# A change to a kernel

A Trainium2 kernel in Tile for eight cores. Each change is traced through the code before it is run; then its result is given, and at the end why.

## The inputs

From the reference program:

~~~python
D_MODEL = 1024
BATCH = 1
SEQ = 512
DEPTH = 2
CHUNK = 64
N_A_LAYERS = DEPTH // 2
N_B_LAYERS = DEPTH - N_A_LAYERS
EPS = 1e-6
RET_HEADS = 4
RET_DK = D_MODEL // RET_HEADS
RET_DV = 2 * RET_DK
RET_QK = RET_HEADS * RET_DK
RET_V = RET_HEADS * RET_DV
RET_IN = 2 * RET_QK + 2 * RET_V
ROPE_BASE = 10000.0
DIFF_HEAD_DIM = 64
DIFF_HEADS = D_MODEL // (2 * DIFF_HEAD_DIM)
DIFF_QK = DIFF_HEADS * 2 * DIFF_HEAD_DIM
DIFF_V = DIFF_HEADS * 2 * DIFF_HEAD_DIM
Q_BLOCK = 128
N_GROUPS = 4
EXPERTS_PER_GROUP = 4
N_EXPERTS = N_GROUPS * EXPERTS_PER_GROUP
TOP_K_IN_GROUP = 2
EXPERT_HIDDEN = D_MODEL
ROUTE_BLOCK = 128
kernel_name = 'yoco_retention_diffattn_hmoe_adaln'
_drawn_inputs = setup_float32
def setup_float32(seed: int = 0) -> dict:
    key = jax.random.key(0)
    ks = jax.random.split(key, 32)
    f32 = jnp.float32
    D = D_MODEL
    def nrm(k, shape, fan_in):
        return jax.random.normal(k, shape, f32) * (fan_in ** -0.5)
    def gain(k, shape):
        return 1.0 + 0.02 * jax.random.normal(k, shape, f32)
    def small(k, shape):
        return 0.01 * jax.random.normal(k, shape, f32)
    return {
        'x': jax.random.normal(ks[0], (BATCH, SEQ, D), f32),
        'c': jax.random.normal(ks[1], (BATCH, D), f32),
        'ada_w': nrm(ks[2], (DEPTH, D, 6 * D), D),
        'ada_b': small(ks[3], (DEPTH, 6 * D)),
        'norm_mix': gain(ks[4], (DEPTH, D)),
        'norm_ffn': gain(ks[5], (DEPTH, D)),
        'ret_w_in': nrm(ks[6], (N_A_LAYERS, D, RET_IN), D),
        'ret_gn': gain(ks[7], (N_A_LAYERS, RET_V)),
        'ret_w_out': nrm(ks[8], (N_A_LAYERS, RET_V, D), RET_V),
        'kv_ada_w': nrm(ks[9], (D, 2 * D), D),
        'kv_ada_b': small(ks[10], (2 * D,)),
        'kv_norm': gain(ks[11], (D,)),
        'kv_w': nrm(ks[12], (D, DIFF_QK + DIFF_V), D),
        'k_norm': gain(ks[13], (DIFF_HEAD_DIM,)),
        'diff_w_q': nrm(ks[14], (N_B_LAYERS, D, DIFF_QK), D),
        'q_norm': gain(ks[15], (N_B_LAYERS, DIFF_HEAD_DIM)),
        'diff_lam': 0.1 * jax.random.normal(ks[16], (N_B_LAYERS, 4, DIFF_HEAD_DIM), f32),
        'diff_subln': gain(ks[17], (N_B_LAYERS, 2 * DIFF_HEAD_DIM)),
        'diff_w_out': nrm(ks[18], (N_B_LAYERS, DIFF_V, D), DIFF_V),
        'moe_w_group': nrm(ks[19], (DEPTH, D, N_GROUPS), D),
        'moe_b_group': small(ks[20], (DEPTH, N_GROUPS)),
        'moe_w_expert': nrm(ks[21], (DEPTH, D, N_EXPERTS), D),
        'moe_b_expert': small(ks[22], (DEPTH, N_EXPERTS)),
        'moe_w1': nrm(ks[23], (DEPTH, N_EXPERTS, D, EXPERT_HIDDEN), D),
        'moe_w3': nrm(ks[24], (DEPTH, N_EXPERTS, D, EXPERT_HIDDEN), D),
        'moe_w2': nrm(ks[25], (DEPTH, N_EXPERTS, EXPERT_HIDDEN, D), EXPERT_HIDDEN),
    }
def setup_float32(seed=0):
    import zlib
    import numpy as np
    out = dict(_drawn_inputs(seed))
    spreads = {}
    factors = {'kv_ada_b': 3.821,
     'kv_norm': 6.432,
     'k_norm': 6.265,
     'q_norm': 8.0,
     'diff_lam': 2.876,
     'diff_subln': 4.726,
     'moe_b_group': 3.62,
     'moe_b_expert': 3.964}
    for name, (base, spread) in spreads.items():
        noise = np.random.default_rng([zlib.crc32(name.encode()), seed]).standard_normal(out[name].shape)
        drawn = base * np.exp(spread * noise) if base else spread * noise
        out[name] = jnp.asarray(drawn.astype(out[name].dtype))
    for name, factor in factors.items():
        out[name] = (out[name] * factor).astype(out[name].dtype)
    return out
def setup_inputs():
    return {k: jnp.asarray(v).astype(jnp.bfloat16) for k, v in setup_float32(0).items()}
~~~

## The kernel

This version passes the check below. Parts that the changes do not touch are left out, as marked.

~~~python
import math
import numpy as np
from concourse import mybir
import concourse.bass as bass
from concourse.kernels.custom_comms import mesh
G = [list(range(8))]
F32 = mybir.dt.float32
F16 = mybir.dt.float16
BF = mybir.dt.bfloat16
ALU = mybir.AluOpType
ACT = mybir.ActivationFunctionType
AX = mybir.AxisListType
EPS = 1e-6
D = 1024
T = 512
LI = 0.8 - 0.6 * math.exp(-0.3)
def input_shard_spec():
    return {}
def _tables():
    half = 128
    inv = (np.float32(1.0) / (np.float32(10000.0) ** (np.arange(half, dtype=np.float32) / np.float32(half)))).astype(np.float32)
    ang = (np.arange(T, dtype=np.float32)[None, :] * inv[:, None]).astype(np.float32)
# ... lines 23 to 31 left out
def kernel(tc, ins, outs):
# ... lines 33 to 41 left out
    fold_np = np.tile(np.eye(64, dtype=np.float32), (2, 2)) / np.float32(D)
# ... lines 43 to 45 left out
    itab = np.concatenate([np.tile(np.arange(1, 513), (128, 1)), np.tile(np.eye(16), (8, 1))], axis=1).astype(np.float16)
# ... lines 47 to 53 left out
    V, S, PE, GP, SY = nc.vector, nc.scalar, nc.tensor, nc.gpsimd, nc.sync
    from contextlib import ExitStack
    es = ExitStack()
    K = es.enter_context(tc.sbuf_pool(name="K", bufs=1))
    DR = es.enter_context(tc.tile_pool(name="DR", bufs=1, space=bass.MemoryType.DRAM))
    def gate(t, dep):
        n = dep.shape[0]
        GP.tensor_copy(t[0:n, 0:8:2, 0:1], dep.unsqueeze(2))
    crow = K.tile([8, 128], BF, name="crow")
    SY.dma_start(out=crow[:], in_=ins["c"][0].rearrange("(k p) -> k p", p=128))
    id32 = K.tile([128, 128], F32, name="id32")
    S.dma_start(out=id32[:], in_=id_d[:, :])
    W = {}
    WN = ["w1a", "w3a", "w1b", "w3b", "w2a", "w2b"]
    def wtile(nm, l):
        W[nm] = K.tile([128, 8, D], BF, name=nm + l, tag=nm)
        return W[nm]
    vh = pid & 1
    def wload(nm, l):
        src = ins["moe_" + nm[:2]]
        t = W[nm][:].rearrange("p k f -> p (k f)").rearrange("p (g f) -> p g f", g=2)
        for gg in range(2):
            e = head + 4 * (gg + (2 if nm[2] == "b" else 0))
            for q in range(2):
                if nm[1] == "2":
                    SY.dma_start(out=t[:, gg, 2048 * q:2048 * q + 2048].rearrange("p (k f) -> p k f", k=2),
                                 in_=src[l, bass.ds(e, 1), bass.ds(vh * 512 + 256 * q, 256), :].rearrange("a (k p) f -> p (a k) f", p=128))
                else:
                    SY.dma_start(out=t[:, gg, 2048 * q:2048 * q + 2048].rearrange("p (k f) -> p k f", k=4),
                                 in_=src[l, bass.ds(e, 1), 512 * q:512 * q + 512, bass.ds(vh * 512, 512)].rearrange("a (k p) f -> p (a k) f", p=128))
# ... lines 84 to 90 left out
    wq, wk, wv, wg = (E1f[:, i * 2048:(i + 1) * 2048].rearrange("p (k f) -> p k f", k=8) for i in range(4))
# ... lines 92 to 96 left out
    bA = K.tile([2, 128], BF, name="bA")
    SY.dma_start(out=bA[:], in_=ada_b[0:1, bass.ds(pid * 256, 256)].rearrange("a (j p) -> (a j) p", p=128))
    xs = K.tile([128, 4, D], BF, name="xs", tag="hk")
    for c in range(4):
        SY.dma_start(out=xs[:, c, :], in_=ins["x"][0, c * 128:(c + 1) * 128, :])
    nmr = K.tile([8, 128], BF, name="nmr")
    S.dma_start(out=nmr[:], in_=ins["norm_mix"][0].rearrange("(k p) -> k p", p=128))
# ... lines 104 to 106 left out
    R = T0cm.__enter__()
    E3 = K.tile([128, 8, T], F32, name="E3", tag="rbx")
    cos, sin, dec = E3[:, 4, :], E3[:, 5, :], E3[:, 6, :]
    id16 = K.tile([128, 128], F16, name="id16")
    V.tensor_copy(id16[:], id32[:])
    one1 = K.tile([1, 128], F32, name="one1")
    V.memset(one1[:], 1.0)
    mh = K.tile([128, 1], F32, name="mh")
    V.memset(mh[:], -0.5)
    epsc = K.tile([128, 1], F32, name="epsc")
    V.memset(epsc[:], EPS)
    ones32 = K.tile([128, 1], F32, name="ones32")
    V.memset(ones32[:], 1.0)
    wz = K.tile([128, 128], F16, name="wz")
    V.memset(wz[:], 0.0)
    SAB = K.tile([128, 240], F16, name="SAB")
    V.memset(SAB[:], 0.0)
    def warm(n, out, rhs):
        for _ in range(n):
            PE.matmul(out, wz[:], rhs, start=True, stop=True)
    onesb = K.tile([128, 128], BF, name="onesb")
    V.memset(onesb[:], 1.0)
    def rsq(t, n):
        V.tensor_scalar(t, t, 1.0 / n, EPS, ALU.mult, ALU.add)
        GP.tensor_tensor(t, t, mh[0:t.shape[0], :].to_broadcast(list(t.shape)), ALU.pow)
    xcur = K.tile([128, T], F32, name="xcur")
    I16 = mybir.dt.int16
    pouti = K.tile([128, 4, 1026], I16, name="pout")
    pout = pouti[:].bitcast(F16)
    def a2a(dst, src):
        mesh.tile_mesh_alltoall_device(tc, dst, src, "R (S p) c f -> S (R p) c f", sizes=dict(c=4, p=16), replica_groups=G)
    def a2a_y(dst, src):
        mesh.tile_mesh_alltoall_device(tc, dst, src, "R (S p) c f -> S (c p) R f", sizes=dict(c=4, p=16), replica_groups=G)
    def ag(dst, src):
        mesh.tile_mesh_allgather_device(tc, dst, src, "R (h p) f -> S (R p) h f", sizes=dict(h=8, p=16), replica_groups=G)
    def ag_w(dst, src):
        mesh.tile_mesh_allgather_device(tc, dst, src, "R (c p) f -> S (R p) c f", sizes=dict(c=4, p=16), replica_groups=G)
    def own_rstd(nm, x, junk, pf):
        ss = K.tile([128, 1], F32, name=nm)
        S.activation(junk, x, ACT.Square, accum_out=ss[:])
        PE.matmul(pf, fold32, ss[:], start=True, stop=True)
        V.tensor_scalar(ss[:], pf, EPS, None, ALU.add)
        GP.tensor_tensor(ss[:], ss[:], mh[:], ALU.pow)
        return ss
    CB = {}
    env_ = {}
    def rb_t(l, pt, st):
        sh = rows[("sh2", l)]
        for k in range(4):
            PE.transpose(pt[:, k * 128:(k + 1) * 128], sh[:, k * 128:(k + 1) * 128], id32[:])
        S.copy(st, pt)
    def rb_m(l, pl, st):
        wr32, br32 = RC[l]
        for k in range(8):
            o = 128 * (k % 4) + 64 * (k // 4)
            PE.matmul(pl, st[:, o:o + 64], wr32[:, k, :], start=(k == 0), stop=False)
        PE.matmul(pl, one1[:, 0:64], br32, start=False, stop=True)
        CB[l] = K.tile([64, 20], F32, name="cb%d" % l)
        S.copy(CB[l][:], pl)
    def ffn_in(l, x, pf, pt, pw_, rhs, copy):
        HB = K.tile([128, 3, T], F16, name="HB%d" % l, tag="hT")
        xa = HB[:, 0:2, :].rearrange("p a f -> p (a f)").bitcast(F32)
        hw = HB[:, 2, :]
        ss = K.tile([128, 1], F32, name="ssm%d" % l)
        jk = K.tile([128, T], F32, name="jkm%d" % l, tag="ac8")
        S.activation(jk[:], x, ACT.Square, accum_out=ss[:])
        V.tensor_tensor(xa, x, rows[("sc2", l)][:], ALU.mult)
# ... lines 174 to 178 left out
        hT32 = K.tile([128, 4, 128], F32, name="hT32%d" % l, tag="sh2x")
        S.copy(hT32[:].rearrange("p k t -> p (k t)"), pt)
        V.scalar_tensor_tensor(hw, xa, ss[:], rows[("sh2", l)][:], ALU.mult, ALU.add)
        hall = K.tile([128, 8, T], F16, name="hall%d" % l, tag="x16")
# ... lines 183 to 187 left out
        lg = K.tile([64, 20], F32, name="lg%d" % l)
# ... lines 189 to 193 left out
    cT = K.tile([128, 8, 2], F16, name="cT")
    x16 = K.tile([128, 4, D], F16, name="x16", tag="x16")
    hT = K.tile([128, 8, T], F16, name="hT", tag="hT")
    colA = K.tile([128, 16], F32, name="colA")
    nmT = K.tile([128, 8], F32, name="nmT")
    a1 = K.tile([128, 8], F32, name="a1")
    ada0 = DR.tile([8, 4, 128], F32, name="ada0")
    ada1 = DR.tile([8, 8, 128], F32, name="ada1")
    def ada(AP, wt, bt, nb, tg):
        pa = AP.tile([128, nb, 2], F32, name="pa", tag=tg)
        for j in range(nb):
            for k in range(8):
                PE.matmul(pa[:, j, :], wt[:, k, j * 128:(j + 1) * 128], cT[:, k, :], start=(k == 0), stop=(k == 7))
        ac = K.tile([128, nb], F32, name="ac%d" % nb)
        V.tensor_reduce(ac[:], pa[:], AX.X, ALU.add)
        pr = AP.tile([nb, 128], F32, name="pr", tag=tg)
        PE.transpose(pr[:], ac[:], id32[:])
        rw = (K if nb == 8 else R).tile([nb, 128], F32, name="rw%d" % nb)
        V.tensor_tensor(rw[:], pr[:], bt[:], ALU.add)
        return rw
    with tc.psum_pool(name="AP", bufs=1) as AP:
        ca = R.tile([8, 128], F32, name="ca")
        S.activation(ca[:], crow[:], ACT.Silu)
        pc = AP.tile([128, 8], F32, name="pc", tag="pc")
# ... lines 218 to 221 left out
        gA = R.tile([16, 128], F32, name="gA")
        mesh.tile_mesh_allgather_device(tc, gA[:], rA[:], "R j f -> S (R j) f", replica_groups=G)
        nm32 = R.tile([8, 128], F32, name="nm32")
        V.tensor_copy(nm32[:], nmr[:])
        pn = AP.tile([128, 8], F32, name="pn", tag="pc")
        PE.transpose(pn[:], nm32[:], id32[0:8, 0:8])
        V.tensor_copy(nmT[:], pn[:])
        ss = K.tile([128, 4], F32, name="ss")
        for c in range(4):
            jk = R.tile([128, D], F32, name="jk", tag=("sT", "o2")[c % 2])
# ... lines 232 to 237 left out
        pw0 = AP.tile([128, T], F32, name="pw0", tag="pa")
# ... lines 239 to 249 left out
        for k in range(8):
            if k % 2 == 0:
                pt2 = AP.tile([128, 2, T], F16, name="pt%d" % k)
# ... lines 253 to 255 left out
        pg = AP.tile([128, 16], F32, name="pg", tag="pc")
# ... lines 257 to 265 left out
        pwm = AP.tile([128, T], F32, name="pwm", tag="pa")
        warm(5, pwm[:], hT[:, 0, :])
    rows = {}
    def load_row(l, n, dep=None):
        i = ["g1", "sh2", "sc2", "g2"].index(n)
        if (n, l) in (("g1", 0), ("g2", 0), ("g2", 1)):
            t = K.tile([128, D], F32, name="%s_%d" % (n, l), tag="g")
            if dep is not None:
                GP.tensor_copy(t[:, 0:4], dep)
            if l == 0:
                SY.dma_start(out=t[:], in_=ada0[2 * i:2 * i + 2, :, :].rearrange("r j f -> (r j f)").partition_broadcast(128))
            else:
                b, e = (i + 2) * 8, (i + 3) * 8
                while b < e:
                    r, j = divmod(b, 6)
                    n_ = min(6 - j, e - b)
                    o = b - (i + 2) * 8
                    SY.dma_start(out=t[:, o * 128:(o + n_) * 128], in_=ada1[r, j:j + n_, :].rearrange("j f -> (j f)").partition_broadcast(128))
                    b += n_
            rows[(n, l)] = t
            return
        t = K.tile([128, T], F32, name="%s_%d" % (n, l), tag=n[0] if n[0] == "g" else n)
        for h in range(2):
            if l == 0:
                SY.dma_start(out=t[64 * h:64 * h + 64, :], in_=ada0[2 * i + h, :, :].rearrange("j f -> (j f)").partition_broadcast(64))
            else:
                s0 = b = (i + 2) * 8 + 4 * h
                while b < s0 + 4:
                    r, j = divmod(b, 6)
                    n_ = min(6 - j, s0 + 4 - b)
                    SY.dma_start(out=t[64 * h:64 * h + 64, (b - s0) * 128:(b - s0 + n_) * 128],
                                 in_=ada1[r, j:j + n_, :].rearrange("j f -> (j f)").partition_broadcast(64))
                    b += n_
        rows[(n, l)] = t
        if n == "sc2":
            nf = K.tile([128, T], BF, name="nf%d" % l, tag="nf")
            for h in range(2):
                SY.dma_start(out=nf[64 * h:64 * h + 64, :], in_=ins["norm_ffn"][l, 512 * h:512 * h + 512].partition_broadcast(64))
            GP.tensor_tensor(t[:], t[:], nf[:], ALU.mult)
            GP.tensor_tensor(t[:], t[:], nf[:], ALU.add)
# ... lines 306 to 315 left out
    bB0 = K.tile([4, 128], BF, name="bB0")
    SY.dma_start(out=bB0[:], in_=ada_b[0:1, bass.ds(pid * 512 + 2048, 512)].rearrange("a (j p) -> (a j) p", p=128))
    SY.dma_start(out=wg, in_=win[:, :, bass.ds(pid * 256 + 4096, 256)])
    gnr = K.tile([2, 128], BF, name="gnr")
# ... lines 320 to 322 left out
    bB1 = K.tile([8, 128], BF, name="bB1")
    SY.dma_start(out=bB1[0:6, :], in_=ada_b[1:2, bass.ds(pid * 768, 768)].rearrange("a (j p) -> (a j) p", p=128))
    SY.dma_start(out=bB1[6:8, :], in_=ins["kv_ada_b"][bass.ds(pid * 256, 256)].rearrange("(j p) -> j p", p=128))
    ct = K.tile([128, 780], F32, name="ct")
# ... lines 327 to 331 left out
    xo16 = R.tile([128, T], BF, name="xo16")
# ... lines 333 to 336 left out
    RC = {}
    def router_consts():
        wr = K.tile([128, 2, 8, 20], BF, name="wr")
        GP.tensor_copy(wr[0:16, 0, 0, 0:4], gA[:, 0:4])
        GP.tensor_copy(wr[0:16, 1, 0, 0:4], gA[:, 0:4])
        br = K.tile([1, 2, 20], BF, name="br")
# ... lines 343 to 345 left out
        SY.dma_start(out=br[:, :, 0:4], in_=ins["moe_b_group"][:, :].unsqueeze(0))
        SY.dma_start(out=br[:, :, 4:20], in_=ins["moe_b_expert"][:, :].unsqueeze(0))
        wr32 = K.tile([128, 2, 8, 20], F32, name="wr32")
        br32 = K.tile([1, 2, 20], F32, name="br32")
        for l in range(2):
            RC[l] = (wr32[:, l, :, :], br32[:, l, :])
        trib = K.tile([128, 128], BF, name="trib")
        def casts():
            GP.tensor_copy(wr32[:], wr[:])
            GP.tensor_copy(br32[:], br[:])
            GP.tensor_copy(trib[:], tri)
            V.tensor_copy(SAB[:, 112:128], ct[:, 772:780].bitcast(F16))
        RC["casts"] = casts
        sel = K.tile([128, 4], F16, name="sel")
# ... lines 360 to 362 left out
    def late_early_loads():
        for n in ("g1", "sh2", "sc2"):
            load_row(0, n)
        SY.dma_start(out=wB1[:, :, 0:768], in_=awv[1][:, :, bass.ds(pid * 768, 768)])
        SY.dma_start(out=wB1[:, :, 768:1024], in_=kvav[:, :, bass.ds(pid * 256, 256)])
        wtile("w1a", "0")
        gate(W["w1a"], gA[:, 0:4])
        wload("w1a", 0)
    with tc.psum_pool(name="RP", bufs=2) as RP:
        gn32 = R.tile([2, 128], F32, name="gn32")
        V.tensor_copy(gn32[:], gnr[:])
        pgn = RP.tile([128, 2], F32, name="pgn", tag="ss")
        PE.transpose(pgn[:], gn32[:], id32[0:2, 0:2])
        gnT = K.tile([128, 2], F32, name="gnT")
        V.tensor_copy(gnT[:], pgn[:])
        qk = {}
        for nm, w in (("q", wq), ("k", wk)):
            ps = []
            for j in range(2):
                p = RP.tile([128, T], F32, name="p%d" % j, tag="p%d" % j)
                for k in range(8):
                    PE.matmul(p[:], w[:, k, j * 128:(j + 1) * 128], hT[:, k, :], start=(k == 0), stop=(k == 7))
                ps.append(p)
            r = R.tile([128, 2, T], F16, name=nm + "r")
# ... lines 387 to 397 left out
        v16 = R.tile([128, 4, 256], F16, name="v16")
        for c in range(4):
            p = RP.tile([128, 256], F32, name="pv", tag="p%d" % (c % 2))
            for k in range(8):
                PE.matmul(p[:], hT[:, k, c * 128:(c + 1) * 128], wv[:, k, :], start=(k == 0), stop=(k == 7))
            S.copy(v16[:, c, :], p[:])
        gs = R.tile([128, 2, T], F16, name="gs")
        for j in range(2):
            p = RP.tile([128, T], F32, name="pgt", tag="p%d" % j)
            for k in range(8):
                PE.matmul(p[:], wg[:, k, j * 128:(j + 1) * 128], hT[:, k, :], start=(k == 0), stop=(k == 7))
            S.activation(gs[:, j, :], p[:], ACT.Silu)
        wog = R.tile([128, 2, D], F16, name="wog")
        for j in range(2):
            for hf in range(2):
                GP.tensor_tensor(wog[:, j, hf * 512:(hf + 1) * 512], wo[:, j, hf * 512:(hf + 1) * 512], rows[("g1", 0)][:, hf * 512:(hf + 1) * 512], ALU.mult)
        sT = R.tile([128, 4, T], F16, name="sT")
        for m in range(4):
            n = T - 128 * m
            p = RP.tile([128, T], F32, name="psc", tag="p2")
# ... lines 418 to 420 left out
        yT = R.tile([128, 2, T], F16, name="yT", tag="kr")
        o2 = R.tile([128, 2, T], BF, name="o2")
        for j in range(2):
            p = RP.tile([128, T], F32, name="po", tag="p%d" % j)
            for m in range(4):
                PE.matmul(p[:, m * 128:T], v16[:, m, j * 128:(j + 1) * 128], sT[:, m, 0:T - 128 * m], start=(m == 0), stop=(m == 3))
            S.activation(o2[:, j, :], p[:], ACT.Square)
            V.scalar_tensor_tensor(yT[:, j, :], p[:], gnT[:, j:j + 1], gs[:, j, :], ALU.mult, ALU.mult)
        pss = RP.tile([128, 4], F32, name="pss", tag="ss")
# ... lines 430 to 433 left out
        for c in range(4):
            for hf in range(2):
                p = RP.tile([128, T], F32, name="pw", tag="p%d" % hf)
# ... lines 437 to 440 left out
                else:
                    S.copy(pout[:, c, 512:1024], p[:])
        RC["casts"]()
        V.tensor_copy(xcur[:], xo16[:])
        rbi = K.tile([128, 4, 1026], I16, name="rb", tag="rbx")
# ... lines 446 to 448 left out
        pt_ = RP.tile([128, T], F32, name="ptb", tag="p2")
        pl_ = RP.tile([64, 20], F32, name="plb", tag="ss")
        st_ = R.tile([128, T], F32, name="stb", tag="sT")
        rb_t(0, pt_[:], st_[:])
        rb_m(0, pl_[:], st_[:])
        for nm in ("w3a",):
            gate(wtile(nm, "0"), rb[:, 0, 0:4])
            wload(nm, 0)
        load_row(0, "g2", rb[:, 0, 0:4])
        pwm = RP.tile([128, T], F32, name="pwm", tag="p2")
        pz = RP.tile([128, T], F32, name="pz", tag="p0")
        PE.matmul(pz[:], id32[:], xcur[:], start=True, stop=False)
        warm(5, pwm[:], pout[:, 3, 512:1024])
        sq = K.tile([128, 4], F32, name="sq")
        V.tensor_copy(sq[:].rearrange("p (r o) -> p r o", o=1), rbi[:, :, 1024:1026].bitcast(F32))
        pf = RP.tile([128, 4], F32, name="pf", tag="ss")
        PE.matmul(pf[:], foldr, sq[:], start=True, stop=True)
        warm(4, pwm[:], rb[:, 3, 0:512])
        s4 = K.tile([128, 4], F32, name="s4")
        V.tensor_scalar(s4[:], pf[:], 1.0 / 512, EPS, ALU.mult, ALU.add)
        GP.tensor_tensor(s4[:], s4[:], mh[:].to_broadcast([128, 4]), ALU.pow)
        dg = K.tile([128, 4, 240], F16, name="dg")
        GP.memset(dg[:], 0.0)
        for h in range(4):
            V.tensor_scalar(dg[:, h, 112:128], SAB[:, 112:128], s4[:, h:h + 1], None, ALU.mult)
        for hf in range(2):
            for h in range(4):
                PE.matmul(pz[:], dg[:, h, 112 - 64 * hf - 16 * h:240 - 64 * hf - 16 * h], rb[:, h, hf * 512:(hf + 1) * 512], start=False, stop=(hf == 1 and h == 3))
        pf = RP.tile([128, 1], F32, name="pfm", tag="ss")
        pt_ = RP.tile([128, T], F32, name="ptm", tag="p1")
        pl_ = RP.tile([128, 20], F32, name="plm", tag="ss")
        hall0, lg0 = ffn_in(0, pz[:], pf[:], pt_[:], pl_, None, True)
    T0cm.__exit__(None, None, None)
    def after_h0(dep):
        pass
    def after_w0(dep):
        for nm in ("w1b", "w3b", "w2a", "w2b"):
            gate(wtile(nm, "0"), dep)
            wload(nm, 0)
    def mid0(dep):
        rc = K.tile([8, 128], F32, name="rc")
        GP.tensor_copy(rc[:, 0:4], dep[0:8, :])
        GP.tensor_copy(rc[:], rB1[:])
        mesh.tile_mesh_allgather_device(tc, ada1[:], rc[:], "R j f -> S R j f", replica_groups=G)
        env["L1"] = l1_prep(nc, ins, K, SY, V, S, PE, GP, ada1, id32, pid, blk, dep)
    def mid1(dep):
        pass
    def after_h1(dep):
        pass
    def after_w1(dep):
        for nm in ("w3b", "w2a", "w2b"):
            gate(wtile(nm, "1"), dep)
            wload(nm, 1)
    env = dict(locals())
    moe(env, 0)
    wq, wk, wv, mc, qn32, _, mk, on, sub, nlam, l1_post = env["L1"]
    with tc.sbuf_pool(name="T1", bufs=1) as R, tc.psum_pool(name="QP", bufs=2) as RP:
        x16, xn = env["x16b"], env["xn"]
        l1_post(RP, xn[:, 0:4])
        pwm = RP.tile([128, T], F32, name="pwm", tag="p3")
        warm(6, pwm[:], xn[:])
        for n in ("g1", "sh2", "sc2"):
            load_row(1, n)
# ... lines 512 to 521 left out
        hT = K.tile([128, 8, T], F16, name="hT1", tag="hT")
        hk = K.tile([128, 8, T], F16, name="hk", tag="hk")
        for k in range(8):
            pt = RP.tile([128, T], F16, name="pt1", tag="p%d" % (k % 2))
            for c in range(4):
                PE.transpose(pt[:, c * 128:(c + 1) * 128], x16[:, (k // 4) * 4 + c, (k % 4) * 128:(k % 4 + 1) * 128], id16[:])
            if k in (1, 5):
                V.tensor_scalar(hk[:, k, :], pt[:], mc[:, 2, k:k + 1], mc[:, 3, k:k + 1], ALU.mult, ALU.add)
            else:
                S.activation(hk[:, k, :], pt[:], ACT.Identity, scale=mc[:, 2, k:k + 1], bias=mc[:, 3, k:k + 1])
            V.tensor_scalar(hT[:, k, :], pt[:], mc[:, 0, k:k + 1], mc[:, 1, k:k + 1], ALU.mult, ALU.add)
        blkb = K.tile([128, 128], BF, name="blkb")
        GP.tensor_copy(blkb[:], blk)
        qkT = {}
        pqs, p2s = [], []
        dmy = R.tile([1, 1], F32, name="dmy")
        S.activation(dmy[:], hk[0:1, 7, 0:1], ACT.Sqrt, scale=0.0, bias=one1[0:1, 0:1])
        q2s, r16s = [], []
        for i, (w, h) in enumerate(((wq, hT), (wk, hk))):
            p = RP.tile([128, T], F32, name="pq", tag="p0")
            for k in range(8):
                PE.matmul(p[:], w[:, k, :], h[:, k, :], start=(k == 0), stop=(k == 7))
            q2 = R.tile([128, T], BF, name="q2%d" % i, tag="e3%d" % i)
            S.activation(q2[:], p[:], ACT.Square)
            pqs.append(p)
            q2s.append(q2)
        for i in range(2):
            p2 = RP.tile([128, 8], F32, name="pq2", tag="p1")
            for c in range(4):
                PE.matmul(p2[:, 2 * c:2 * c + 2], q2s[i][:, c * 128:(c + 1) * 128], blkb[:, 0:128:64], start=True, stop=True)
            rs = R.tile([128, 8], F32, name="rs%d" % i)
            S.activation(rs[:], p2[:], ACT.Sqrt, scale=1.0 / 64, bias=epsc[:])
            V.reciprocal(rs[:], rs[:])
            r16 = R.tile([128, 8, 64], F16, name="r16%d" % i, tag=("a3", "y16")[i])
            V.tensor_copy(r16[:], rs[:].unsqueeze(2).to_broadcast([128, 8, 64]))
            r16s.append(r16)
        v16 = R.tile([128, 4, 128], F16, name="v1")
        for c in range(4):
            p = RP.tile([128, 128], F32, name="pv1", tag="p%d" % (2 + c % 2))
            for k in range(8):
                PE.matmul(p[:], hk[:, k, c * 128:(c + 1) * 128], wv[:, k, :], start=(k == 0), stop=(k == 7))
            S.copy(v16[:, c, :], p[:])
        for i in range(2):
            pb = RP.tile([128, T], F32, name="pb", tag="p1")
            for c in range(4):
                PE.matmul(pb[:, c * 128:(c + 1) * 128], r16s[i][:, 2 * c:2 * c + 2, :].rearrange("p a b -> p (a b)"), id16[:], start=True, stop=True)
            rq = R.tile([128, T], F32, name="rq%d" % i)
            S.copy(rq[:], pb[:])
            o = R.tile([128, T], F16, name="qk"[i] + "T")
            V.scalar_tensor_tensor(o[:], pqs[i][:], qn32[:, i:i + 1], rq[:], ALU.mult, ALU.mult)
            qkT["qk"[i]] = o
        S.activation(dmy[:], rq[0:1, 0:1], ACT.Exp, scale=0.0)
        y16 = R.tile([128, 4, 128], F16, name="y16")
        es_, sms, as_, ivs, pos_ = {}, {}, {}, {}, {}
        for i in (3, 2, 1, 0):
            n = 128 * (i + 1)
            sm = R.tile([128, 2], F32, name="sm%d" % i)
            for t in range(2):
                p = RP.tile([128, T], F32, name="psx", tag="p%d" % (2 + t))
                pl = slice(64 * t, 64 * t + 64)
                PE.matmul(p[:, 0:n], qkT["q"][pl, i * 128:(i + 1) * 128], qkT["k"][pl, 0:n], start=True, stop=False)
                PE.matmul(p[:, n - 64:n], mk[:], on[:, T - 64:T], start=False, stop=True)
                mx = R.tile([128, 1], F32, name="mx", tag="mx", bufs=4)
                V.tensor_reduce(mx[:], p[:, 0:n], AX.X, ALU.max, negate=True)
                e = R.tile([128, n], F16, name="e%d%d" % (i, t))
                S.activation(e[:], p[:, 0:n], ACT.Exp, bias=mx[:], accum_out=sm[:, t:t + 1])
                es_[i, t] = e
            sms[i] = sm
        for i in (3, 2, 1, 0):
            n = 128 * (i + 1)
            sm = sms[i]
            iv = R.tile([128, 2], F32, name="iv%d" % i)
            V.reciprocal(iv[:], sm[:])
            rr = R.tile([128, 1], F32, name="rr%d" % i)
            V.scalar_tensor_tensor(rr[:], sm[:, 0:1], iv[:, 1:2], nlam[:], ALU.mult, ALU.mult)
            a = R.tile([128, n], F16, name="a%d" % i)
            V.scalar_tensor_tensor(a[:], es_[i, 1][:], rr[:], es_[i, 0][:], ALU.mult, ALU.add)
            as_[i], ivs[i] = a, iv
        so = R.tile([128, 4], F32, name="so")
        for i in (3, 2, 1, 0):
            n = 128 * (i + 1)
            pt = RP.tile([128, T], F16, name="pta", tag="p0")
            for j in range(i + 1):
                PE.transpose(pt[:, j * 128:(j + 1) * 128], as_[i][:, j * 128:(j + 1) * 128], id16[:])
            aT = R.tile([128, T], F16, name="aT", tag="aT", bufs=2)
            S.copy(aT[:, 0:n], pt[:, 0:n])
            po = RP.tile([128, 128], F32, name="po1", tag="p1" if i > 1 else "p2")
            for j in range(i + 1):
                PE.matmul(po[:], aT[:, j * 128:(j + 1) * 128], v16[:, j, :], start=(j == 0), stop=(j == i))
            jo = R.tile([128, 128], F32, name="jo", tag="jo", bufs=2)
            S.activation(jo[:], po[:], ACT.Square, scale=ivs[i][:, 0:1], accum_out=so[:, i:i + 1])
            pos_[i] = po
        pt_ = RP.tile([128, T], F32, name="ptb1", tag="p0")
        st_ = R.tile([128, T], F32, name="stb1", tag="rq0")
        rb_t(1, pt_[:], st_[:])
        pl_ = RP.tile([64, 20], F32, name="plb1", tag="p3")
        rb_m(1, pl_[:], st_[:])
        for i in (2, 0):
            V.tensor_scalar(so[:, i:i + 2], so[:, i:i + 2], 1.0 / 128, EPS, ALU.mult, ALU.add)
            GP.tensor_tensor(so[:, i:i + 2], so[:, i:i + 2], mh[:].to_broadcast([128, 2]), ALU.pow)
            for ii in (i + 1, i):
                V.tensor_tensor(so[:, ii:ii + 1], so[:, ii:ii + 1], ivs[ii][:, 0:1], ALU.mult)
                V.scalar_tensor_tensor(y16[:, ii, :], pos_[ii][:], so[:, ii:ii + 1], sub[:], ALU.mult, ALU.mult)
        yb = K.tile([64, 8, 128], F16, name="yb", tag="rbx")
# ... lines 626 to 628 left out
        pwm = RP.tile([128, T], F32, name="pwm", tag="p3")
        warm(4, pwm[:], aT[:, 0:1].to_broadcast([128, T]))
        yT = R.tile([128, 8, 192], F16, name="yT1")
        GP.memset(yT[:], 0.0)
        pt = RP.tile([128, 8, 64], F16, name="pty", tag="p0")
        for r in range(8):
            PE.transpose(pt[:, r, :], yb[:, r, :], id16[0:64, 0:64])
        V.tensor_copy(yT[:, :, 64:128], pt[:])
        p = RP.tile([128, T], F32, name="pz1", tag="p1")
        for hf in range(2):
            for r in range(8):
                PE.matmul(p[:], yT[:, r, 64 - 64 * hf:192 - 64 * hf], wo[:, r, hf * 512:(hf + 1) * 512], start=(hf == 0 and r == 0), stop=(hf == 1 and r == 7))
        t1 = R.tile([128, T], F32, name="tz1", tag="rq1")
        V.tensor_tensor(t1[:], p[:], rows[("g1", 1)][:], ALU.mult)
        V.tensor_tensor(xcur[:], xcur[:], t1[:], ALU.add)
        pf = RP.tile([128, 1], F32, name="pfm1", tag="p2")
        pt_ = RP.tile([128, T], F32, name="ptm1", tag="p0")
        pl_ = RP.tile([128, 20], F32, name="plm1", tag="p2")
        env["hall1"], env["lg1"] = ffn_in(1, xcur[:], pf[:], pt_[:], pl_, None, False)
        load_row(1, "g2")
    moe(env, 1)
    ob = env["ob"]
    og = K.tile([128, 2, 8, T // 2], BF, name="og", tag="x16")
# ... lines 652 to 661 left out
def l1_prep(nc, ins, K, SY, V, S, PE, GP, ada1, id32, pid, blk, dep):
    wq = K.tile([128, 8, 128], BF, name="wq1")
    wk = K.tile([128, 8, 128], BF, name="wk1")
    wv = K.tile([128, 8, 128], BF, name="wv1")
    adT = K.tile([32, 128], F32, name="adT")
    nr = K.tile([16, 128], BF, name="nr")
# ... lines 668 to 670 left out
    qn = K.tile([128, 2], BF, name="qn")
# ... lines 672 to 675 left out
    lamt = K.tile([128, 4, 64], BF, name="lamt")
    GP.tensor_copy(lamt[:, 0, 0:4], dep)
    SY.dma_start(out=lamt[:], in_=ins["diff_lam"][0].partition_broadcast(128))
    sub = K.tile([128, 128], BF, name="sub")
    SY.dma_start(out=sub[:], in_=ins["diff_subln"][0].partition_broadcast(128))
    kvw = ins["kv_w"].rearrange("(k p) f -> p k f", p=128)
    mk = K.tile([1, 128], BF, name="mk")
    GP.memset(mk[:], 0.0)
    GP.memset(mk[:, 0:64], -1e30)
    on = K.tile([1, T], BF, name="on")
    GP.memset(on[:], 0.0)
    GP.memset(on[:, T - 64:T], 1.0)
    if True:
        SY.dma_start(out=adT[0:4, :], in_=ada1[1, 2:6, :])
        SY.dma_start(out=adT[4:8, :], in_=ada1[2, 0:4, :])
        SY.dma_start(out=adT[8:14, :], in_=ada1[0, 0:6, :])
        SY.dma_start(out=adT[14:16, :], in_=ada1[1, 0:2, :])
        for r in range(4):
            SY.dma_start(out=adT[16 + 2 * r:18 + 2 * r, :], in_=ada1[4 + r, 6:8, :])
            SY.dma_start(out=adT[24 + 2 * r:26 + 2 * r, :], in_=ada1[r, 6:8, :])
        SY.dma_start(out=wq[:], in_=ins["diff_w_q"][0].rearrange("(k p) f -> p k f", p=128)[:, :, bass.ds(pid * 128, 128)])
        SY.dma_start(out=wk[:], in_=kvw[:, :, bass.ds(pid * 128, 128)])
        SY.dma_start(out=wv[:], in_=kvw[:, :, bass.ds(pid * 128 + 1024, 128)])
    def post(RP, dep):
        pad = RP.tile([128, 32], F32, name="pad", tag="p0")
        PE.transpose(pad[:], adT[:], id32[0:32, 0:32])
        nr32 = K.tile([16, 128], F32, name="nr32")
        lp = K.tile([128, 2, 64], F32, name="lp")
        GP.tensor_copy(nr32[:, 0:4], dep[0:16, :])
        GP.tensor_copy(qn32[:], dep[:, 0:2])
        GP.tensor_copy(lp[:, 0, 0:4], dep)
        V.tensor_copy(nr32[:], nr[:])
        p = RP.tile([128, 16], F32, name="pnr", tag="p1")
        PE.transpose(p[:], nr32[:], id32[0:16, 0:16])
        nrc = K.tile([128, 16], F32, name="nrc")
        V.tensor_copy(nrc[:], p[:])
        for i in range(2):
            V.scalar_tensor_tensor(mc[:, 2 * i, :], pad[:, 16 * i:16 * i + 8], 1.0, nrc[:, 8 * i:8 * i + 8], ALU.add, ALU.mult)
            V.tensor_copy(mc[:, 2 * i + 1, :], pad[:, 16 * i + 8:16 * i + 16])
        V.tensor_scalar(qn32[:, 0:1], qn[:, 0:1], 0.125, None, ALU.mult)
        V.tensor_copy(qn32[:, 1:2], qn[:, 1:2])
        V.tensor_tensor(lp[:], lamt[:, 0:4:2, :], lamt[:, 1:4:2, :], ALU.mult)
        ls = K.tile([128, 2], F32, name="ls")
# ... lines 719 to 723 left out
    mc = K.tile([128, 4, 8], F32, name="mc")
    qn32 = K.tile([128, 2], F32, name="qn32")
    subs = K.tile([128, 128], F32, name="subs")
    nlam = K.tile([128, 1], F32, name="nlam")
    return wq, wk, wv, mc, qn32, blk, mk, on, subs, nlam, post
def moe(env, l):
    (tc, nc, ins, K, W, rows, RC, xcur, id32, id16, onesb, one1, rsq, ag, a2a, pout, V, S, PE, GP, SY) = (
        env[n] for n in "tc nc ins K W rows RC xcur id32 id16 onesb one1 rsq ag a2a pout V S PE GP SY".split())
    trib, iot, iop, sel = RC["c"]
    I32 = mybir.dt.int32
    ET = mybir.EngineType
    with tc.sbuf_pool(name="M%d" % l, bufs=1) as M, tc.psum_pool(name="MP%d" % l, bufs=1) as MP:
        pm = [MP.tile([128, T], F32, name="pm%d" % i) for i in range(2)]
        hall, lg = env["hall%d" % l], env["lg%d" % l]
        env["after_h%d" % l](hall[:, 0, 0:4])
        sbp = [MP.tile([128, 2 * T], F32, name="sb%d" % i) for i in range(3)]
        hw = env["env_"]["hw%d" % l]
        for i in range(6):
            env["warm"](2 if i < 3 else 1, sbp[i % 3][:, 0:T], hw)
            if i < 3:
                env["warm"](1, sbp[i][:, T:2 * T], hw)
        gm = M.tile([64, 1], F32, name="gm")
        V.tensor_reduce(gm[:], lg[:, 0:4], AX.X, ALU.max, negate=True)
        ge = M.tile([64, 4], F32, name="ge")
        gs = M.tile([64, 1], F32, name="gs")
        S.activation(ge[:], lg[:, 0:4], ACT.Exp, bias=gm[:], accum_out=gs[:])
        mk = M.tile([64, 4], F32, name="mk")
        V.tensor_scalar(mk[:], lg[:, 0:4], gm[:], 0.0, ALU.add, ALU.is_ge)
        V.tensor_scalar(mk[:], mk[:], -1.0, 1e30, ALU.add, ALU.mult)
        em = M.tile([64, 16], F32, name="em")
        V.tensor_tensor(em[:].rearrange("p (g e) -> p g e", e=4), lg[:, 4:20].rearrange("p (g e) -> p g e", e=4),
                        mk[:].unsqueeze(2).to_broadcast([64, 4, 4]), ALU.add)
        m8 = M.tile([64, 8], F32, name="m8")
        V.max(m8[:], em[:])
        w12 = M.tile([64, 2], F32, name="w12")
        V.tensor_tensor(w12[:, 1:2], m8[:, 1:2], m8[:, 0:1], ALU.subtract)
        S.activation(w12[:, 1:2], w12[:, 1:2], ACT.Exp)
        dn = M.tile([64, 1], F32, name="dn")
# ... lines 762 to 764 left out
        W1 = M.tile([64, 16], F32, name="W1")
        V.tensor_scalar(W1[:], em[:], m8[:, 1:2], w12[:, 1:2], ALU.is_equal, ALU.mult)
        W0 = M.tile([64, 16], F32, name="W0")
        V.tensor_scalar(W0[:], em[:], m8[:, 0:1], w12[:, 0:1], ALU.is_equal, ALU.mult)
        wt = M.tile([64, 16], F16, name="wt")
        V.tensor_tensor(wt[:], W0[:], W1[:], ALU.add)
        wall = M.tile([128, 4, 16], F16, name="wall")
        env["ag_w"](wall[:], wt[:])
        env["after_w%d" % l](wall[:, 0, 0:4])
        ws = M.tile([128, 4, 4, 4], F16, name="ws")
        V.tensor_tensor(ws[:], wall[:].rearrange("p c (g e) -> p c g e", e=4), sel[:].unsqueeze(1).unsqueeze(1).to_broadcast([128, 4, 4, 4]), ALU.mult)
        w4 = M.tile([128, 4, 4], F32, name="w4")
        V.tensor_reduce(w4[:], ws[:], AX.X, ALU.add)
        mb = M.tile([128, 4, 4], BF, name="mb")
# ... lines 779 to 783 left out
        ci = M.tile([1, 8], I32, name="ci")
# ... lines 785 to 788 left out
        s1 = M.tile([128, 4, 2], F32, name="s1")
        s1b = M.tile([128, 4, 2], F32, name="s1b")
# ... lines 791 to 793 left out
        P = M.tile([128, 4, 2, T], BF, name="P", tag="P")
# ... lines 795 to 797 left out
        c4 = M.tile([128, 4], F32, name="c4")
        V.tensor_copy(c4[:], cnt)
        nA = M.tile([128, 1], F32, name="nA")
        Bb = M.tile([128, 4], F32, name="Bb")
# ... lines 802 to 807 left out
        cs = M.tile([128, 4, 4], F32, name="cs")
# ... lines 809 to 812 left out
        s16 = M.tile([128, 2, 4], F16, name="s16")
# ... lines 814 to 818 left out
        def vload(eng, a, b, lo):
            _, v = nc.values_load_multi_w_load_instructions(ci[0:1, a:b], engines=(eng,), min_val=lo, max_val=512, skip_runtime_bounds_check_because=why)
            return v
        def widths(i):
            rgs = vload(ET.PE, i, i + 2, 1)
            for j in (i, i + 1):
                sr = PE.shape_register(j)
                PE.move_shape([sr], [[(1 if j % 2 else -1, rgs[j - i])]])
                srs.append(sr)
        def wv(nm, g):
            t = W[nm + "ab"[g // 2]][:].rearrange("p k f -> p (k f)").rearrange("p (g f) -> p g f", g=2)[:, g % 2, :]
            return t.rearrange("p (k f) -> p k f", f=D if nm == "w2" else 512)
# ... lines 831 to 835 left out
        def side(ap, g):
            return (ap[..., 0:512] if g % 2 else ap[..., 511::-1]).shape_from_register(srs[g])
        yE = K.tile([128, 2, 8 * T], F16, name="yE%d" % l, tag="rbx")
        yT = yE[:, 0, :].rearrange("p (k t) -> p k t", k=4)
        ysl = yE[:, 1, :].rearrange("p (h s d) -> p h s d", h=2, s=4)
        xA = K.tile([128, 8, T], BF, name="xT%d" % l, tag="hk")
# ... lines 842 to 860 left out
        hid = K.tile([128, 4, 2, T], BF, name="hid%d" % l, tag="hT")
        PT = M.tile([128, 4, T], F16, name="PT")
        wbc = M.tile([128, T], F32, name="wbc", tag="hw")
        for sp in range(2):
            for m in range(4):
# ... lines 866 to 878 left out
                sa = M.tile([128, T], F32, name="sa", tag="sa", bufs=2)
# ... lines 880 to 903 left out
        def tr(hf):
            for st in range(4):
                p = pm[st // 2][:].bitcast(F16).rearrange("p (s f) -> p s f", s=2)
                for m in range(4):
                    PE.transpose(p[:, st % 2, m * 128:(m + 1) * 128], yT[:, m, st * 128:(st + 1) * 128], id16[:])
                if st == 1:
                    V.tensor_copy(ysl[:, hf, 0:2, :], p)
                elif st == 3:
                    S.copy(ysl[:, hf, 2:4, :], p)
        def comb(hf):
            for c2 in range(2):
                p2 = sbp[2 - c2]
                for cc in range(2):
                    c = 2 * c2 + cc
                    for st in range(4):
                        PE.matmul(p2[:, cc * T:cc * T + T], PT[:, st, c * 128:(c + 1) * 128], ysl[:, hf, st, :], start=(st == 0), stop=(st == 3))
                    V.tensor_tensor(pout[:, c, hf * 512:hf * 512 + 512], p2[:, cc * T:cc * T + T], g2[:, hf * 512:hf * 512 + 512], ALU.mult)
# ... lines 921 to 926 left out
        r0 = K.tile([128, 4, T], F16, name="r0%d" % l, tag="hk")
        a2a(r0[:], pout[:, :, 0:512])
        comb(1)
        r1 = K.tile([128, 4, T], F16, name="r1%d" % l, tag="hT")
# ... lines 931 to 933 left out
        SAB = env["SAB"]
# ... lines 935 to 938 left out
        if l == 0:
            jk = M.tile([128, T], F32, name="jk1", tag="sa", bufs=2)
            ss = env["own_rstd"]("ss1", p, jk[:], pm[1][:, 0:1])
            xn = M.tile([128, T], F16, name="xn1")
            V.tensor_scalar(xn[:], p, ss[:], None, ALU.mult)
            env["x16b"] = K.tile([128, 8, T], F16, name="x16b", tag="x16")
# ... lines 945 to 947 left out
        else:
            ob = K.tile([128, T], BF, name="ob", tag="sh2")
# ... lines 950 to 953 left out
~~~

## The check

Each version is built for the chip and then run in the instruction-level simulator with its race detector on. The run must end, and the outputs must be finite and agree with the reference within bounds. A version can fail by a data race, a semaphore race, a deadlock, NaN or inf, wrong values, a read of memory that it has not written, or a refusal by the build. The simulator fills memory that was never written with NaN and refuses most reads of bytes that still belong to an earlier tile. Tile gives a tile its slot at its first write; tiles of one tag take their slots in the order in which the code first writes them, while other ready work may be reordered; a deadlock over slots is found when the kernel is built.

## Change 1, to the kernel above

~~~diff
--- before.py
+++ after.py
@@ -491,6 +491,8 @@
         GP.tensor_copy(rc[:], rB1[:])
         mesh.tile_mesh_allgather_device(tc, ada1[:], rc[:], "R j f -> S R j f", replica_groups=G)
         env["L1"] = l1_prep(nc, ins, K, SY, V, S, PE, GP, ada1, id32, pid, blk, dep)
+        load_row(1, "sh2")
+        load_row(1, "sc2")
     def mid1(dep):
         pass
     def after_h1(dep):
@@ -505,10 +507,30 @@
     with tc.sbuf_pool(name="T1", bufs=1) as R, tc.psum_pool(name="QP", bufs=2) as RP:
         x16, xn = env["x16b"], env["xn"]
         l1_post(RP, xn[:, 0:4])
+        wf = K.tile([128, 3, 8, 128], F16, name="wf", tag="hk")
+        mc16 = K.tile([128, 4, 8], F16, name="mc16")
+        V.tensor_copy(mc16[:], mc[:])
+        for i, (w, mi) in enumerate(((wq, 0), (wk, 2), (wv, 2))):
+            (V, V, GP)[i].tensor_tensor(wf[:, i, :, :], w[:], mc[:, mi, :].unsqueeze(2).to_broadcast([128, 8, 128]), ALU.mult)
+        pb_ = RP.tile([128, 2], F32, name="pbq", tag="p2")
+        for i, w in enumerate((wq, wk)):
+            for k in range(8):
+                PE.matmul(pb_[:, i:i + 1], w[:, k, :], mc16[:, 2 * i + 1, k:k + 1], start=(k == 0), stop=(k == 7))
+        bqk = K.tile([128, 2], F32, name="bqk")
+        V.tensor_copy(bqk[:], pb_[:])
+        pv_ = RP.tile([1, 128], F32, name="pbv", tag="p3")
+        for k in range(8):
+            PE.matmul(pv_[:], mc16[:, 3, k:k + 1], wv[:, k, :], start=(k == 0), stop=(k == 7))
+        bv = K.tile([1, 128], F32, name="bv")
+        V.tensor_copy(bv[:], pv_[:])
+        pt_ = RP.tile([128, T], F32, name="ptb1", tag="p2")
+        st_ = R.tile([128, T], F32, name="stb1", tag="rq0")
+        rb_t(1, pt_[:], st_[:])
+        pl_ = RP.tile([64, 20], F32, name="plb1", tag="p3")
+        rb_m(1, pl_[:], st_[:])
         pwm = RP.tile([128, T], F32, name="pwm", tag="p3")
-        warm(6, pwm[:], xn[:])
-        for n in ("g1", "sh2", "sc2"):
-            load_row(1, n)
+        warm(5, pwm[:], xn[:])
+        load_row(1, "g1")
         for nm in ("w1a", "w3a", "w2b"):
             if nm == "w2b":
                 wo = wtile(nm, "o")
@@ -520,29 +542,27 @@
             gate(t, x16[:, 0, 0:4])
             wload(nm, 1)
         hT = K.tile([128, 8, T], F16, name="hT1", tag="hT")
-        hk = K.tile([128, 8, T], F16, name="hk", tag="hk")
         for k in range(8):
             pt = RP.tile([128, T], F16, name="pt1", tag="p%d" % (k % 2))
             for c in range(4):
                 PE.transpose(pt[:, c * 128:(c + 1) * 128], x16[:, (k // 4) * 4 + c, (k % 4) * 128:(k % 4 + 1) * 128], id16[:])
-            if k in (1, 5):
-                V.tensor_scalar(hk[:, k, :], pt[:], mc[:, 2, k:k + 1], mc[:, 3, k:k + 1], ALU.mult, ALU.add)
+            if k % 2:
+                V.tensor_copy(hT[:, k, :], pt[:])
             else:
-                S.activation(hk[:, k, :], pt[:], ACT.Identity, scale=mc[:, 2, k:k + 1], bias=mc[:, 3, k:k + 1])
-            V.tensor_scalar(hT[:, k, :], pt[:], mc[:, 0, k:k + 1], mc[:, 1, k:k + 1], ALU.mult, ALU.add)
+                S.copy(hT[:, k, :], pt[:])
         blkb = K.tile([128, 128], BF, name="blkb")
         GP.tensor_copy(blkb[:], blk)
         qkT = {}
         pqs, p2s = [], []
         dmy = R.tile([1, 1], F32, name="dmy")
-        S.activation(dmy[:], hk[0:1, 7, 0:1], ACT.Sqrt, scale=0.0, bias=one1[0:1, 0:1])
+        S.activation(dmy[:], hT[0:1, 6, 0:1], ACT.Sqrt, scale=0.0, bias=one1[0:1, 0:1])
         q2s, r16s = [], []
-        for i, (w, h) in enumerate(((wq, hT), (wk, hk))):
+        for i in range(2):
             p = RP.tile([128, T], F32, name="pq", tag="p0")
             for k in range(8):
-                PE.matmul(p[:], w[:, k, :], h[:, k, :], start=(k == 0), stop=(k == 7))
+                PE.matmul(p[:], wf[:, i, k, :], hT[:, k, :], start=(k == 0), stop=(k == 7))
             q2 = R.tile([128, T], BF, name="q2%d" % i, tag="e3%d" % i)
-            S.activation(q2[:], p[:], ACT.Square)
+            S.activation(q2[:], p[:], ACT.Square, bias=bqk[:, i:i + 1])
             pqs.append(p)
             q2s.append(q2)
         for i in range(2):
@@ -559,16 +579,17 @@
         for c in range(4):
             p = RP.tile([128, 128], F32, name="pv1", tag="p%d" % (2 + c % 2))
             for k in range(8):
-                PE.matmul(p[:], hk[:, k, c * 128:(c + 1) * 128], wv[:, k, :], start=(k == 0), stop=(k == 7))
+                PE.matmul(p[:], hT[:, k, c * 128:(c + 1) * 128], wf[:, 2, k, :], start=(k == 0), stop=False)
+            PE.matmul(p[:], one1[:], bv[:], start=False, stop=True)
             S.copy(v16[:, c, :], p[:])
         for i in range(2):
             pb = RP.tile([128, T], F32, name="pb", tag="p1")
             for c in range(4):
                 PE.matmul(pb[:, c * 128:(c + 1) * 128], r16s[i][:, 2 * c:2 * c + 2, :].rearrange("p a b -> p (a b)"), id16[:], start=True, stop=True)
             rq = R.tile([128, T], F32, name="rq%d" % i)
-            S.copy(rq[:], pb[:])
+            S.activation(rq[:], pb[:], ACT.Copy, scale=qn32[:, i:i + 1])
             o = R.tile([128, T], F16, name="qk"[i] + "T")
-            V.scalar_tensor_tensor(o[:], pqs[i][:], qn32[:, i:i + 1], rq[:], ALU.mult, ALU.mult)
+            V.scalar_tensor_tensor(o[:], pqs[i][:], bqk[:, i:i + 1], rq[:], ALU.add, ALU.mult)
             qkT["qk"[i]] = o
         S.activation(dmy[:], rq[0:1, 0:1], ACT.Exp, scale=0.0)
         y16 = R.tile([128, 4, 128], F16, name="y16")
@@ -611,11 +632,6 @@
             jo = R.tile([128, 128], F32, name="jo", tag="jo", bufs=2)
             S.activation(jo[:], po[:], ACT.Square, scale=ivs[i][:, 0:1], accum_out=so[:, i:i + 1])
             pos_[i] = po
-        pt_ = RP.tile([128, T], F32, name="ptb1", tag="p0")
-        st_ = R.tile([128, T], F32, name="stb1", tag="rq0")
-        rb_t(1, pt_[:], st_[:])
-        pl_ = RP.tile([64, 20], F32, name="plb1", tag="p3")
-        rb_m(1, pl_[:], st_[:])
         for i in (2, 0):
             V.tensor_scalar(so[:, i:i + 2], so[:, i:i + 2], 1.0 / 128, EPS, ALU.mult, ALU.add)
             GP.tensor_tensor(so[:, i:i + 2], so[:, i:i + 2], mh[:].to_broadcast([128, 2]), ALU.pow)
@@ -627,7 +643,7 @@
         gate(wtile("w1b", "1"), yb[:, 0, 0:4])
         wload("w1b", 1)
         pwm = RP.tile([128, T], F32, name="pwm", tag="p3")
-        warm(4, pwm[:], aT[:, 0:1].to_broadcast([128, T]))
+        warm(9, pwm[:], aT[:, 0:1].to_broadcast([128, T]))
         yT = R.tile([128, 8, 192], F16, name="yT1")
         GP.memset(yT[:], 0.0)
         pt = RP.tile([128, 8, 64], F16, name="pty", tag="p0")
~~~

### Trace

1. The diff, hunk by hunk.
 - `mid0`: adds `load_row(1, "sh2")` and `load_row(1, "sc2")` after `l1_prep` (K tags `sh2`, `sc2`, `nf`; DRAM tile `ada1`).
 - Start of T1: new `wf` (K tag `hk`), `mc16`, `bqk`, `bv`; PSUM `pbq` (p2), `pbv` (p3); `ptb1` moves to p2, `stb1` (R tag `rq0`) and `plb1` (p3) move up; `warm` 6 to 5; only `g1` is loaded here.
 - Transposes: `hk` goes, `hT` holds plain `pt`.
 - Dummy Sqrt reads `hT[0:1, 6, 0:1]`; q/k matmuls use `wf` and `hT`; Square gets `bias=bqk`.
 - v: `wf[:, 2]`, plus one F32 matmul `one1` x `bv`.
 - `rq` takes scale `qn32`; `o` becomes (pq + bqk) * rq.
 - The old rb block goes; `warm` 4 to 9.

2. Hunk 1, slots. Does the layer-1 `sh2`/`sc2` take a slot still being read? Each tag has bufs=1. After `load_row` itself, the printed readers of the layer-0 rows are `rb_t(0, ...)`, `V.tensor_tensor(xa, x, rows[("sc2", l)][:], ...)` and the `scalar_tensor_tensor` with `sh2`, all in `ffn_in(0)` or before, hence traced before `moe(env, 0)`. `hT32` uses `sh2x`, a different tag. The next printed holder of `sh2` is `ob` in `moe(1)`, after `rb_t(1)` and `ffn_in(1)` have read the row. Tag order is sh2_0, sh2_1, ob; each first write follows the preceding tile's last read.

3. Hunk 1, data. For `sh2`, i=1, h=0: b=24, so r=4, j=0, n_=4: one DMA. h=1: b=28, r=4, j=4, n_=2, then b=30, r=5, j=0, n_=2. For `sc2`, i=2: b=32 gives r=5, j=2, n_=4; b=36 gives r=6, j=0. These bytes of `ada1` are written by the all-gather two lines earlier, and `l1_prep` already reads `ada1` on SY behind it. `sc2` gets its `nf` multiply and add on GP as before. `rows` is filled before T1 reads it. The call site of `mid0` is in left-out lines, but `env["L1"]` is set only there, so it runs in `moe(0)`.

4. `wf`. Size is 3*8*128*2 = 6144 bytes against the tag's 8*512*2 = 8192, so the tag does not grow. Holders in order: `xs`, `xT0`, `r00`, `wf`, `xT1`, `r01`. `r00` is consumed inside `moe(0)`; `wf` is last read by the v matmuls, before `moe(1)` writes `xT1`. No cycle arises. Operands: BF weights, F32 `mc` broadcast on the last dim, F16 out, all SBUF at partition 0, legal for VectorE and for GpSimd.

5. `mc`. Who writes it before it is copied? `post` writes `mc[:, 2 * i, :]` and `mc[:, 2 * i + 1, :]` for i=0,1, all four rows, and `l1_post` precedes the copy. Row 0 is q scale, 1 q shift, 2 kv scale, 3 kv shift. `wf` uses 0, 2, 2, the same assignment that the removed code gave to `hT` and `hk`. Biases use rows 2i+1 = 1 and 3, and v uses 3.

6. Bias matmuls. `pb_[:, 0:1]` closes after eight matmuls, then `pb_[:, 1:2]` opens with start in the same bank. Could that damage column 0? The Trainium skill's PSUM page says the first flag clears bits over the bank, not data, and the first group adds nothing afterwards, so column 0 stays. Shapes: [128,128] x [128,1] gives [128,1]; [128,1] x [128,128] gives [1,128]. BF with F16 operands is the mix `w` with `h` already had.

7. v group. Trip c=0: eight F16 matmuls, k=0 start, none stopping, then `one1` [1,128] x `bv` [1,128], both F32, start=False, stop=True, into the same [128,128]. Every token row gets `bv`. The bits for those columns were set at k=0, so the last matmul adds. `pz` mixes F32 and F16 in one group likewise.

8. Algebra. wq^T(x*s + b) = (wq*s)^T x + wq^T b. Square is of p + bqk, so the norm sees the full q. `rq` = pb*qn, `o` = (pq + bqk)*rq: the former product plus bias. `scalar_tensor_tensor` has one PSUM tensor, a [P,1] SBUF scalar and an SBUF tensor, which is legal. `ACT.Copy` with a per-partition scale: the tables page says the ACTIVATE takes scale as pointer; Copy has its own operand handling there, and no printed line settles whether that drops a pointer scale. A small doubt remains. F16 range is ample: weights near 0.03 times about 6.4.

9. PSUM slots. Eight banks: p0 to p3 at bufs=2. p2: pbq, ptb1, pv1 (c=0, 2), psx, po1 (i=1, 0), pfm1, plm1. p3: pbv, plb1, pwm, pv1, psx, pwm. pwm needs the slot of pbv, freed by the copy to `bv`, which waits on nothing later. pv1 needs ptb1 and pbq, both copied out early. p0 loses ptb1; pq0 and pq1 hold both p0 slots until `o`, then `pta` follows as before.

10. `stb1` on `rq0`. Written by `S.copy` in `rb_t`, read by `rb_m`, then `rq0` is written after; the order has merely reversed. `CB[1]` is K and is in place before `ffn_in(1)`. The removed block took no other reader with it.

11. `xn` across pools. `env["xn"]` appears to be `xn1` from the pool M0, which has closed (its assignment is left out). Formerly `warm(6, pwm[:], xn[:])` came before any R tile; now `stb1` (2048 bytes) is written first. Could it sit on `xn1`? `stb1` is the first R tile of T1, while `xn1` is first written late in M0, behind `P` (8192), `PT` (4096), `wbc` (2048) and two `sa` (4096), over 18 KiB in. If both pools fill in order from the same base, `stb1` covers M0's first small tiles and not `xn1`. The layout rule is not printed, so a residue of doubt stays here: an overlap would mean a cycle.

12. Remaining items. `hT[0:1, 6, 0:1]` is written by `S.copy` at k=6, even, on the same engine, and Tile tracks the dependency. With scale 0 and bias 1 the Sqrt is finite. No printed line still names `hk` as a variable after its removal. `aT` survives for `warm(9, ...)`, whose sink `pwm` nobody reads. K grows by `mc16` 64, `bqk` 8 and `bv` 512 bytes before padding; the total cannot be formed.

13. Weighing. No printed line shows a fault. The riskiest new access is the read of `xn` after `stb1` is written, closed by `stb1` being T1's first tile and `xn1` lying late in M0. Next comes `Copy` with pointer scale. The forecast is that the version should pass.

Verdict before the run: it passes the check (chance of passing: 84 in 100).

### Result

The version deadlocked.

~~~text
concourse.bass_interp.DeadlockException: Deadlock detected!
Tile g2_1_2218 (needed by I-2219, InstDMACopy from kernel.py::283) is waiting for a slot of tag 'g' of pool 'K' (bufs=1); all of that tag's slots are held by g1_1_1805.
Tile pv1_1945 (needed by I-1946, InstMatmult from kernel.py::582) is waiting for a slot of tag 'p2' of pool 'QP' (bufs=2); all of that tag's slots are held by ptb1_1780, pv1_1923.
If the tiles on a line above must be live at the same time, raise bufs= for their tag or give some of them another tag.
Core 0, ins I-1712, BassTilePoolBoundary (release boundary of pool M0) from kernel.py::751 deadlocked waiting for instruction I-1804, InstMatmult from kernel.py::126 to complete in instruction I-1712
Core 0, ins I-1712, BassTilePoolBoundary (release boundary of pool M0) from kernel.py::751 deadlocked waiting for instruction I-1800, InstMatmult from kernel.py::126 to complete in instruction I-1712
Core 0, ins I-1713, BassTilePoolBoundary (alloc boundary of pool T1) from kernel.py::507 deadlocked waiting for instruction I-1712, BassTilePoolBoundary (release boundary of pool M0) from kernel.py::751 to complete in instruction I-1713
Core 0, ins I-1786, InstTensorCopy from kernel.py::157 deadlocked waiting for instruction I-1713, BassTilePoolBoundary (alloc boundary of pool T1) from kernel.py::507 to complete in instruction I-1786
Core 0, ins I-1788, InstMatmult from kernel.py::162 deadlocked waiting for instruction I-1786, InstTensorCopy from kernel.py::157 to complete in instruction I-1788
Core 0, ins I-1788, InstMatmult from kernel.py::
~~~

## Trying a fix

The boundary lines give a ring, whatever bytes step 11 weighed. I-1712 releases pool M0 and waits for I-1800 and I-1804, matmuls of `warm`. They are likely those of `warm(5, pwm[:], xn[:])`, with `xn` the tile `xn1` of M0. I-1713 opens T1 and waits for I-1712. I-1786, the copy of `rb_t` into `stb1`, T1's first tile, waits for I-1713, and I-1788, of `rb_m`, waits for I-1786. `pwm` is first written after `plb1`, which shares tag p3, so the warm matmuls stand behind I-1788. The moved rb block set this off. The g2_1 and pv1 lines follow from the stall; the message is cut. Every read of `xn` must precede T1's first tile. Moving the warm-up keeps the early rb block in place; no other printed read has this slip.

~~~diff
--- before.py
+++ after.py
@@ -524,4 +524,6 @@
         bv = K.tile([1, 128], F32, name="bv")
         V.tensor_copy(bv[:], pv_[:])
+        pwm = RP.tile([128, T], F32, name="pwm", tag="p3")
+        warm(5, pwm[:], xn[:])
         pt_ = RP.tile([128, T], F32, name="ptb1", tag="p2")
         st_ = R.tile([128, T], F32, name="stb1", tag="rq0")
@@ -529,6 +531,4 @@
         pl_ = RP.tile([64, 20], F32, name="plb1", tag="p3")
         rb_m(1, pl_[:], st_[:])
-        pwm = RP.tile([128, T], F32, name="pwm", tag="p3")
-        warm(5, pwm[:], xn[:])
         load_row(1, "g1")
         for nm in ("w1a", "w3a", "w2b"):
~~~

The warm matmuls now need `xn`, `wz` and a p3 slot, and in tag p3 they follow pbv and not `plb1`, so M0 can be released before `stb1` is written. Tag p3 runs pbv, pwm, plb1; plb1 takes the slot of pbv, already copied to `bv`. No tile is added and no space total changes. What remains is a fault hidden by the deadlock: the `Copy` with a pointer scale, or rounding in the F16 `wf`. Both look minor beside the closed ring. Chance of passing: 88 in 100.

The patched version passed the check.

The run confirms that the deadlock is gone and that the `ACT.Copy` scale and F16 `wf` stay within bounds; the patched version was not run on a chip. The patch cures the fault, giving up only the warm-up's place behind the router block. "Every read of `xn` must precede T1's first tile" holds for the order in time, which the boundary itself enforces; in the code only a read that would be ordered behind `stb1`'s write closes the ring. That `xn` is `xn1` rests on a left-out assignment, but the pass after moving only the matmuls that read it bears this out.

## Why change 1 failed

The rule that decides the case comes from the message: a tile of T1 may be written only after every reader of M0's tiles has finished, because the boundary stands for the whole pool. Before the change `warm(6, pwm[:], xn[:])` stood before any write to T1, and `rb_t(1, ...)` came far later, so nothing that the release waited for stood behind the opening of T1.

On a chip. The build stops while the instructions are being ordered, so no program exists and nothing reaches a chip.

The trace in hindsight. Step 11 went wrong. It noticed that `xn` appears to belong to M0 and that `stb1` is now written first, then asked only whether "`stb1` covers M0's first small tiles and not `xn1`". It assumed that single tiles wait by byte overlap, while the boundary stands for the whole pool.

Step 9 had the other half: "pwm needs the slot of pbv, freed by the copy to `bv`, which waits on nothing later". It treated the slot as the only constraint and left out that `pwm` follows `plb1` in tag `p3`, whose first write needs `stb1`. Its "both copied out early" was false for `ptb1`, whose copy writes `stb1` and is the stuck one. Step 10, "the order has merely reversed", tested `stb1` against `rq0` alone.

Step 13 named the right access but closed it with the layout argument. The doubt over `ACT.Copy` in step 8 names lines that the patched version also has.

To carry over. When a change puts a write to a newly opened pool's tile ahead of a read of a tile from the pool just closed, check whether that read must follow the write, through tag order or data. If it must, and the new pool lies on the closed pool's bytes, the pool boundary by default closes a cycle whatever the addresses of the two tiles are.
